# A change to a kernel

A Trainium2 kernel in raw Bass. Each change is traced through the code before it is run; then its result is given, and at the end why.

## The inputs

From the reference program:

~~~python
D_MODEL = 1024
BATCH = 1
SEQ = 2048
DEPTH = 1
DEC_BATCH = 8
DEC_SEQ = 16
PAST_LEN = 4096
CHUNK = 64
POOL_WINDOWS = (2, 4, 8, 16)
POOL_PAST = max(POOL_WINDOWS) - 1
POOL_WIDTH = D_MODEL // 4
POOL_GROUP = POOL_WIDTH // len(POOL_WINDOWS)
CONV_WIDTH = 3 * D_MODEL // 8
CONV_K = 31
SCONV_WIDTH = D_MODEL - POOL_WIDTH - CONV_WIDTH
SCONV_K = 3
MIX_WIDTH = POOL_WIDTH + CONV_WIDTH + SCONV_WIDTH
IN_WIDTH = POOL_WIDTH + 2 * CONV_WIDTH + 3 * SCONV_WIDTH
D_FF = -(-8 * D_MODEL // (3 * 256)) * 256
EPS = 1e-6
kernel_name = 'hybrid_pool_conv_streaming_step'
_drawn_inputs = setup_inputs
def setup_inputs(seed: int = 0) -> dict:
    key = jax.random.key(seed)
    ks = jax.random.split(key, 25)
    f32 = jnp.float32
    def nrm(k, shape, s):
        return jax.random.normal(k, shape, f32) * s
    D = D_MODEL
    return {
        'x_prompt': nrm(ks[0], (BATCH, SEQ, D), 1.0),
        'x_sample': nrm(ks[1], (DEC_BATCH, DEC_SEQ, D), 1.0),
        'c_prompt': nrm(ks[2], (BATCH, D), 1.0),
        'c_sample': nrm(ks[3], (DEC_BATCH, D), 1.0),
        'state_pool': nrm(ks[4], (DEPTH, DEC_BATCH, POOL_PAST, POOL_WIDTH), 1.0),
        'state_conv': nrm(ks[5], (DEPTH, DEC_BATCH, CONV_K - 1, CONV_WIDTH), 0.5),
        'state_sconv': nrm(ks[6], (DEPTH, DEC_BATCH, SCONV_K - 1, SCONV_WIDTH), 1.0),
        'w_ada': nrm(ks[7], (DEPTH, D, 6 * D), 0.5 * D ** -0.5),
        'b_ada': nrm(ks[8], (DEPTH, 6 * D), 0.02),
        'g_pre_mix': 1.0 + nrm(ks[9], (DEPTH, D), 0.05),
        'g_post_mix': 1.0 + nrm(ks[10], (DEPTH, D), 0.05),
        'g_pre_ffn': 1.0 + nrm(ks[11], (DEPTH, D), 0.05),
        'g_post_ffn': 1.0 + nrm(ks[12], (DEPTH, D), 0.05),
        'w_in': nrm(ks[13], (DEPTH, D, IN_WIDTH), D ** -0.5),
        'w_pool': nrm(ks[14], (DEPTH, len(POOL_WINDOWS), POOL_GROUP, POOL_GROUP), POOL_GROUP ** -0.5),
        's_pool': 1.0 + nrm(ks[15], (DEPTH, POOL_WIDTH), 0.05),
        'w_dw': nrm(ks[16], (DEPTH, CONV_K, CONV_WIDTH), CONV_K ** -0.5),
        'b_dw': nrm(ks[17], (DEPTH, CONV_WIDTH), 0.02),
        'ln_g': 1.0 + nrm(ks[18], (DEPTH, CONV_WIDTH), 0.05),
        'ln_b': nrm(ks[19], (DEPTH, CONV_WIDTH), 0.02),
        'w_sc': nrm(ks[20], (DEPTH, SCONV_K, SCONV_WIDTH), SCONV_K ** -0.5),
        'w_out': nrm(ks[21], (DEPTH, MIX_WIDTH, D), MIX_WIDTH ** -0.5),
        'w_gate': nrm(ks[22], (DEPTH, D, D_FF), D ** -0.5),
        'w_up': nrm(ks[23], (DEPTH, D, D_FF), D ** -0.5),
        'w_down': nrm(ks[24], (DEPTH, D_FF, D), D_FF ** -0.5),
    }
def setup_inputs(seed=0):
    import zlib
    import numpy as np
    out = dict(_drawn_inputs(seed))
    spreads = {}
    factors = {'g_post_mix': 3.474,
     'g_pre_ffn': 2.9,
     'g_post_ffn': 4.042,
     's_pool': 7.748,
     'b_dw': 8.0,
     'ln_g': 7.315,
     'ln_b': 37.401}
    for name, (base, spread) in spreads.items():
        noise = np.random.default_rng([zlib.crc32(name.encode()), seed]).standard_normal(out[name].shape)
        drawn = base * np.exp(spread * noise) if base else spread * noise
        out[name] = __import__('jax').numpy.asarray(drawn.astype(out[name].dtype))
    for name, factor in factors.items():
        out[name] = (out[name] * factor).astype(out[name].dtype)
    return out
~~~

## The kernel

This version passes the check below. Parts that the changes do not touch are left out, as marked.

~~~python
from contextlib import ExitStack
import concourse.bass as bass
from concourse import mybir
F32 = mybir.dt.float32
F32R = mybir.dt.float32r
BF16 = mybir.dt.bfloat16
ALU = mybir.AluOpType
ACT = mybir.ActivationFunctionType
P = 128
D = 1024
KD = D // P
T_SAMPLE, T_PROMPT = 128, 2048
SEQS, STEPS = 8, 16
TILES = (T_SAMPLE + T_PROMPT) // P
TB = 3
NT = [3, 2, 3, 3, 3, 3]
NB = len(NT)
T0 = [sum(NT[:b]) for b in range(NB)]
assert sum(NT) == TILES
N = TB * P
RUNS = NT[0] * P // STEPS
EPS = 1e-6
ALIGN, OPERAND = 64, 1024
ROWS = 1 + SEQS
C_PAD, STRIPS = 32, 4
BIAS = C_PAD * (STRIPS - 1) + ROWS
MOD_K = BIAS + 1
WINDOWS = (2, 4, 8, 16)
PAST = max(WINDOWS) - 1
NPOOL, NCONV, NSC = 2, 3, 3
TAPS, STAPS = 31, 3
HIST, SHIST = TAPS - 1, STAPS - 1
NMIX = NPOOL + NCONV + NSC
FF = 2816
WSUM = 512
NF = FF // P
ORDER = [("a", 0), ("g", 0), ("a", 1), ("g", 1), ("a", 2), ("g", 2), ("h", 0), ("c", 0), ("b", 0),
         ("h", 1), ("c", 1), ("b", 1), ("h", 2), ("c", 2), ("b", 2), ("x", 0), ("x", 1)]
NIN = len(ORDER)
SLOT = {"a": 0, "g": 3, "h": 6, "c": 9, "b": 12}
COL0 = {"x": 0, "a": 256, "g": 640, "h": 1024, "b": 1408, "c": 1792}
Y = [("h", 0), ("g", 0), ("g", 1), ("h", 1), ("h", 2), ("a", 0), ("a", 1), ("a", 2)]
Y_ROW = {"g": 0, "a": NPOOL, "h": NPOOL + NCONV}
HIGH = {("h", 0): ("c", 0), ("h", 1): ("c", 1), ("h", 2): ("c", 2),
        ("a", 0): ("b", 1), ("a", 1): ("b", 2), ("a", 2): ("b", 0)}
NY1 = NPOOL + NSC
RING = 6
LEAD = 4
ADA_SHIFT, ADA_HEAD, ADA_ALL = 2 * KD, 3 * KD, 6 * KD
EARLY = 6
STREAM = [("ada", n) for n in range(ADA_HEAD - 2)]
for j_ in range(NIN):
    STREAM.append(("in", 0, j_))
    if j_ < 2:
        STREAM.append(("ada", ADA_HEAD - 2 + j_))
STREAM += [("ada", n) for n in range(ADA_HEAD, ADA_ALL)]
STREAM += [("in", 1, j_) for j_ in range(EARLY)]
for c_ in range(NB):
    STREAM += [("out", c_, k_) for k_ in range(NMIX)]
    if c_ + 1 < NB:
        STREAM += [("in", c_ + 1, j_) for j_ in range(0 if c_ else EARLY, NIN)]
    if c_:
        STREAM += [("dn", c_ - 1, k_) for k_ in range(NF)]
    STREAM += [("gu", c_, m_, i_) for m_ in range(NF) for i_ in range(2)]
STREAM += [("dn", NB - 1, k_) for k_ in range(NF)]
TOTAL = len(STREAM)
UNIT = {key: n for n, key in enumerate(STREAM)}
SPLITS = []
for key_ in STREAM:
    SPLITS.append((SPLITS[-1] if SPLITS else 0) + (key_[0] != "ada"))
NORMS = [("M", 0), ("M", 1), ("F", 0)]
RES = [("mix", 0)]
for c_ in range(1, NB):
    if c_ + 1 < NB:
        NORMS.append(("M", c_ + 1))
    NORMS.append(("F", c_))
    RES += [("mix", c_), ("ffn", c_ - 1)]
RES.append(("ffn", NB - 1))
CHUNKS_AFTER = {0: [0, 1], 1: [2], 2: [3], 3: [4], 4: [5], 5: [6], 6: [7]}
STATS_AT = [14, 8, 8, 8, 8]
IN_FIRST, IN_ADA = 4, 3
IN_PROJ = [None, (6, 3), (5, 3), (5, 3), (5, 3), (5, 3)]
IN_DOWN = 3
IN_GATE_UP = [8, 5, 5, 5, 5]
HEAD = 8
ADA_PAIR = (0, 1, 0, 1, 2, 0)
C_ID, C_EPS, C_NHALF = 0, P, P + TB
C_END = C_NHALF + TB
E_ONES, E_SELP, E_SELS, E_CNT = 0, P, 2 * P, 3 * P
E_FOLD = E_CNT + NPOOL * PAST
E_END = E_FOLD + ROWS + 1
Q_G1, Q_G2, Q_SP, Q_WDW, Q_BDW, Q_LG, Q_LB, Q_WSC = 0, 8, 16, 18, 18 + 93, 114, 117, 120
Q_END = Q_WSC + 9
class Steps:
    def __init__(self, sem):
        self.sem, self.n = sem, 0
    def step(self, instruction):
        instruction.then_inc(self.sem, 1)
        self.n += 1
        return self.n
def norm(kind, b):
    return NORMS.index((kind, b))
def tiles_before_norm(q):
    return sum(NT[b] for _, b in NORMS[:q])
def loads_before_norm(q):
    return sum(NT[b] for kind, b in NORMS[:q] if kind == "M")
def tiles_before_res(r):
    return sum(NT[b] for _, b in RES[:r])
def tile_order(r):
    kind, b = RES[r]
    return [0, 1] if NT[b] == 2 else [0, 1, 2] if kind == "mix" else [2, 0, 1]
def res_tile(r, t):
    return tiles_before_res(r) + tile_order(r).index(t) + 1
def res_all(r):
    return tiles_before_res(r + 1)
def evac_count(b, j):
    return NIN * b + j + 1
def ff_count(b, m):
    return NF * b + m + 1
def stage(b, i):
    return 4 * b + i + 1
def build(nc, x_all, c_all, consts, consts_a, cols, gpost, b_ada, w_ada, w_mix, w_pool, w_gu, w_dn,
# ... lines 123 to 125 left out
    with ctx:
        def sb(name, shape, dt=F32, scope=ctx, align=ALIGN):
            return scope.enter_context(nc.sbuf_tensor(name, shape, dt, align_bytes=align))
        def sem(name):
            return ctx.enter_context(nc.semaphore(name))
# ... lines 131 to 134 left out
            raw = sb("raw", [P, RING, D], scope=under, align=OPERAND)
# ... lines 136 to 168 left out
            c_s = sb("c_s", [P, KD, C_PAD], scope=under)
# ... lines 170 to 172 left out
        G_RING = 3
        g_hi = sb("g_hi", [P, G_RING, N], F32R, align=OPERAND)
        g_lo = sb("g_lo", [P, G_RING, N], F32R, align=OPERAND)
        ps = ctx.enter_context(nc.psum_tensor("ps", [P, 8, 512], F32))
# ... lines 177 to 185 left out
        w_landed = [sem(f"w_landed{i}") for i in range(RING)]
# ... lines 187 to 201 left out
        w_used = sem("w_used")
# ... lines 203 to 235 left out
        y_v = y_all.rearrange("(n p) d -> p n d", p=P)
        def landed(n):
            return 16 * (n // RING + 1)
        def chan(ap):
            return ap.rearrange("p (k m) -> p k m", k=KD)
        def pslot(kind, j):
            return pr[:, SLOT[kind] + j, :]
        def y_low(i):
            kind, j = Y[i]
            return y_pr[:, SLOT[kind] + j, :]
        def y_high(i):
            if Y[i][0] == "g":
                return y_ws[:, Y[i][1], 0:N]
            kind, j = HIGH[Y[i]]
            return y_pr[:, SLOT[kind] + j, :]
        def mix_ps(t):
            return ps[:, 2 + 2 * t:4 + 2 * t, :].rearrange("p a n -> p (a n)")
        def gu_bank(m, i):
            return (6 if m % 2 else 0) + i
        block = ctx.enter_context(nc.Block())
        @block.sync
        def _(sp):
            def source(n):
                key = STREAM[n]
                if key[0] == "ada":
                    return w_ada[key[1]]
                if key[0] == "in":
                    return w_mix[key[2]]
                if key[0] == "out":
                    return w_mix[NIN + key[2]]
                if key[0] == "gu":
                    return w_gu[2 * key[2] + key[3]]
                return w_dn[key[2]]
            def load(*key):
                n = UNIT[key]
                if n >= RING:
                    sp.wait_ge(w_used, n - RING + 1)
                sp.dma_start(raw[:, n % RING, :], source(n)).then_inc(w_landed[n % RING], 16)
            def load_x(b):
                for t in range(NT[b]):
                    sp.dma_start(xt[:, t, :], x_v[:, T0[b] + t, :]).then_inc(x_landed, 16)
            def load_res(src, b):
                for t in range(NT[b]):
                    sp.dma_start(xr[:, t, :], src[:, T0[b] + t, :]).then_inc(res_landed, 16)
            def store(dst, kind, b):
                sp.wait_ge(res_tiles, res_all(RES.index((kind, b))))
                sp.dma_start(dst[:, T0[b]:T0[b] + NT[b], :], xr[:, 0:NT[b], :]).then_inc(stored, 16)
            def wait_stored(kind, b):
                sp.wait_ge(stored, 16 * (RES.index((kind, b)) + 1))
            sp.dma_start(c_sb[:, :, :], c_all).then_inc(c_landed, 16)
            for n in range(RING):
                load("ada", n)
            load_x(0)
            sp.dma_start(con[:, :], consts).then_inc(const_landed, 16)
            sp.dma_start(col[:, :], cols).then_inc(const_landed, 16)
            sp.dma_start(mod[BIAS:MOD_K, :, :], b_ada[:, 0:3]).then_inc(bias_landed[0], 16)
            sp.dma_start(con_a[:, :], consts_a).then_inc(const_landed, 16)
            for n in range(RING, ADA_HEAD - 2):
                load("ada", n)
            sp.dma_start(u_s[:, :, 0:SEQS, :], st_conv).then_inc(state_landed, 16)
            sp.dma_start(su_s[:, :, 0:SEQS, :], st_sconv).then_inc(state_landed, 16)
            sp.dma_start(xa_s[:, :, :, :], st_pool).then_inc(state_landed, 16)
            for j in range(NIN):
                load("in", 0, j)
                if j < 2:
                    load("ada", ADA_HEAD - 2 + j)
                if j == 2:
                    sp.wait_ge(t_full, KD)
                    load_x(1)
                if j == 4:
                    sp.wait_ge(cols_full, 1)
                    sp.dma_start(mod[BIAS:MOD_K, 0:2, :], b_ada[:, 3:5]).then_inc(bias_landed[1], 16)
                    for i, dst in enumerate((gate1, gate2)):
                        sp.dma_start(dst[:, :], gpost[i:i + 1, :].to_broadcast([P, D])).then_inc(gpost_landed, 16)
                if j == 6:
                    sp.wait_ge(w_pool_zeroed, 1)
                    for g in range(len(WINDOWS)):
                        h = 64 * (g % 2)
                        sp.dma_start(w_pl[h:h + 64, g // 2, h:h + 64], w_pool[g]).then_inc(w_pool_landed, 16)
                if j == 10:
                    load_res(x_v, 0)
            for n in range(ADA_HEAD, ADA_ALL):
                load("ada", n)
                if n == 5 * KD:
                    sp.wait_ge(gates_full, 2)
                    sp.dma_start(mod[BIAS:MOD_K, 2:3, :], b_ada[:, 5:6]).then_inc(bias_landed[2], 16)
            for j in range(EARLY):
                load("in", 1, j)
            def store_states(last):
                b = NB - 1 if last else 0
                sp.wait_ge(z_ready, NCONV * (b + 1))
                sp.wait_ge(pooled_ready, NPOOL * (b + 1))
                sp.wait_ge(yc_ready, NSC * (b + 1))
                n = NT[b] * P
                for src, dst in (((xa[:, :, n:n + PAST], o_pool_p), (u[:, :, n:n + HIST], o_conv_p),
                                  (su[:, :, n:n + SHIST], o_sconv_p)) if last else
                                 ((xa_s[:, :, :, :], o_pool_s), (u_s[:, :, 0:SEQS, :], o_conv_s),
                                  (su_s[:, :, 0:SEQS, :], o_sconv_s))):
                    sp.dma_start(dst, src).then_inc(states_stored, 16)
            for c in range(NB):
                for k in range(NMIX):
                    load("out", c, k)
                if c + 1 < NB:
                    for j in range(0 if c else EARLY, NIN):
                        load("in", c + 1, j)
                        if c == 0 and j == EARLY + 2:
                            store_states(False)
# ... lines 343 to 348 left out
                if c:
                    for k in range(NF):
                        load("dn", c - 1, k)
                        if c == NB - 1 and k == 11:
                            store(x1_v, "mix", c)
# ... lines 354 to 357 left out
                for m in range(NF):
                    for i in range(2):
                        load("gu", c, m, i)
                    if m == 4 and c + 2 < NB:
                        sp.wait_ge(t_full, KD * (norm("F", c) + 1))
# ... lines 363 to 372 left out
                    if m == 15 and c == NB - 2:
                        store_states(True)
            for k in range(NF):
                load("dn", NB - 1, k)
            r = RES.index(("ffn", NB - 1))
            for t in tile_order(r):
                sp.wait_ge(res_tiles, res_tile(r, t))
                sp.dma_start(y_v[:, T0[NB - 1] + t, :], xr[:, t, :]).then_inc(stored, 16)
            sp.wait_ge(states_stored, 16 * 6)
            sp.wait_ge(stored, 16 * (len(RES) - 1 + NT[NB - 1]))
        @block.tensor
        def _(pe):
            def mm(out, lhsT, rhs, start, stop):
                return nc.tensor.matmul(out, lhsT, rhs, start=start, stop=stop, skip_group_check=True)
            def wait_split(n):
                pe.wait_ge(w_lo, SPLITS[n])
            def ada_unit(i):
                n, g, k = UNIT["ada", i], i // KD, i % KD
                pair = ADA_PAIR[g]
                if k == 0 and g in (2, 3):
                    pe.wait_ge(ada_read, g - 1)
                elif k == 0 and g == 4:
                    pe.wait_ge(mod_ready, 2)
                    pe.wait_ge(gates_made, 1)
                elif k == 0 and g == 5:
                    pe.wait_ge(ada_read, 3)
                    pe.wait_ge(gates_made, 2)
                pe.wait_ge(w_landed[n % RING], landed(n))
                for h in range(2):
                    w = slice(512 * h, 512 * h + 512)
                    strip = C_PAD * (k % STRIPS)
                    last = nc.tensor.matmul(ps[strip:strip + C_PAD, 2 + 2 * pair + h, :], c_s[:, k, :],
                                            raw[:, n % RING, w], start=k < STRIPS, stop=k >= KD - STRIPS,
                                            tile_position=(0, strip), skip_group_check=True)
                last.then_inc(w_used, 1)
            def ada_columns(bank):
                for i in range(2):
                    for k in range(KD):
                        o = (i * KD + k) * (ROWS + 1)
                        last = mm(ps[:, bank, o:o + ROWS + 1], mod[:, i, k * P:(k + 1) * P],
                                  con_a[0:MOD_K, E_FOLD:E_FOLD + ROWS + 1], True, True)
                last.then_inc(cols_full, 1)
            def gate_rows(i, bank):
                e = E_SELP if i % 2 else E_SELS
                for h in range(2):
                    last = mm(ps[:, bank + h, :], con_a[0:MOD_K, e:e + P], mod[:, 2, 512 * h:512 * h + 512], True, True)
                last.then_inc(gates_full, 1)
            def transposes(q, k):
                if k == 0:
                    pe.wait_ge(xn_ready, q + 1)
                if k >= 2:
                    pe.wait_ge(t_read, KD * q + k - 1)
                for t in range(NT[NORMS[q][1]]):
                    last = nc.tensor.transpose(ps[:, k % 2, t * P:(t + 1) * P], xt[:, t, k * P:(k + 1) * P], ident)
                last.then_inc(t_full, 1)
            def by_columns(n, out, q, w, wait_h):
                s = n % RING
                w_h, w_l = chan(whi[:, s, :]), chan(wlo[:, s, :])
                for k in range(KD):
                    if wait_h:
                        pe.wait_ge(h_lo_ready, KD * q + k + 1)
                    mm(out, w_h[:, k, :], h_hi[:, k, 0:w], k == 0, False)
                    mm(out, w_h[:, k, :], h_lo[:, k, 0:w], False, False)
                    last = mm(out, w_l[:, k, :], h_hi[:, k, 0:w], False, k == KD - 1)
                last.then_inc(w_used, 1)
            def project(b, j):
                n, q, w = UNIT["in", b, j], norm("M", b), NT[b] * P
                if j >= 2:
                    pe.wait_ge(evac_done, evac_count(b, j - 2))
                elif b == 1:
                    pe.wait_ge(t_read, KD * (q + 1))
                else:
                    pe.wait_ge(t_read, KD * q + KD - 1 + j)
                wait_split(n)
                by_columns(n, ps[:, j % 2, 0:w], q, w, j == 0)
            def by_rows(n, high, low, first, end, nt, r, ff=None):
                s = n % RING
                for t in range(nt):
                    if first and r is not None and t < NT[RES[r][1]]:
# ... lines 452 to 456 left out
                    for st, mv, one, two in ((high, whi, first, False), (high, wlo, False, False),
                                             (low, whi, False, end)):
                        for h in range(2):
                            w = slice(512 * h, 512 * h + 512)
                            last = mm(ps[:, 2 + 2 * t + h, :], st[:, c], mv[:, s, w], one, two)
                last.then_inc(w_used, 1)
            def mix_out(c, k):
                n, r = UNIT["out", c, k], RES.index(("mix", c))
                pe.wait_ge(y_lo_ready, NMIX * c + k + 1)
                if k == 0 and c == 0:
                    pe.wait_ge(gates_made, 4)
                wait_split(n)
                by_rows(n, y_high(k), y_low(k), k == 0, k == NMIX - 1, NT[c], r - 1 if r else None,
                        c - 1 if c else None)
            def down(b, k):
                n, r = UNIT["dn", b, k], RES.index(("ffn", b))
                at = NF * b + k
                pe.wait_ge(g_lo_ready, at + 1)
                wait_split(n)
                by_rows(n, g_hi[:, at % G_RING, :], g_lo[:, at % G_RING, :], k == 0, k == NF - 1, NT[b], r - 1, b)
            def gate_up(b, m):
                q, w = norm("F", b), NT[b] * P
                for i in range(2):
                    n = UNIT["gu", b, m, i]
                    if m >= 2:
                        pe.wait_ge(g_ready if i else silu_ready, ff_count(b, m - 2))
                    elif m == 0:
                        pe.wait_ge(t_read, KD * q + KD - 1 + i)
                    elif i == 0:
                        pe.wait_ge(res_tiles, res_tile(RES.index(("ffn", b - 1)), NT[b - 1] - 1) if b
                                   else res_all(0))
                    wait_split(n)
                    by_columns(n, ps[:, gu_bank(m, i), 0:w], q, w, m == 0 and i == 0)
            def statistics(b, i):
                w = NT[b] * P
                out = ps[:, 2 + i, 0:w]
                if i < NPOOL:
                    if b == 0 and i == 0:
                        pe.wait_ge(w_pool_landed, 16 * len(WINDOWS))
                        pe.wait_ge(ada_read, 6)
                        pe.wait_ge(mod_ready, 4)
                    pe.wait_ge(pooled_ready, NPOOL * b + i + 1)
                    last = mm(out, w_pl[:, i, :], pslot("g", i)[:, 0:w], True, True)
                elif i == 2:
                    pe.wait_ge(z_ready, NCONV * (b + 1))
                    for j in range(NCONV):
                        last = mm(out, ones, pslot("a", j)[:, 0:w], j == 0, j == NCONV - 1)
                else:
                    pe.wait_ge(zsq_ready, NCONV * (b + 1))
                    for j in range(NCONV):
                        last = mm(out, ones, pslot("b", j)[:, 0:w], j == 0, j == NCONV - 1)
                last.then_inc(stage_full, 1)
            pe.wait_ge(c_ready, 1)
            for i in range(ADA_SHIFT):
                ada_unit(i)
            pe.wait_ge(const_landed, 48)
            transposes(0, 0)
            transposes(0, 1)
            ada_unit(ADA_SHIFT)
            ada_unit(ADA_SHIFT + 1)
            pe.wait_ge(bias_landed[0], 16)
            pe.wait_ge(ada_read, 2)
            ada_columns(6)
            ada_unit(ADA_SHIFT + 2)
            for k in range(2, KD):
                transposes(0, k)
                if k % 2:
                    ada_unit(ADA_SHIFT + 2 + k // 2)
            for j in range(NIN):
                project(0, j)
                if j < 2:
                    ada_unit(ADA_HEAD - 2 + j)
            pe.wait_ge(ada_read, 3)
            gate_rows(0, 6)
            for i in range(ADA_HEAD, ADA_ALL):
                ada_unit(i)
                if i == ADA_HEAD + 1:
                    pe.wait_ge(evac_done, evac_count(0, NIN - 1))
                if i < 5 * KD and i % 2:
                    transposes(1, (i - ADA_HEAD) // 2)
                if i == 4 * KD - 1:
                    gate_rows(1, 2)
                if i == 5 * KD + 3:
                    pe.wait_ge(bias_landed[1], 16)
                    pe.wait_ge(ada_read, 5)
                    ada_columns(4)
            for i in range(3):
                statistics(0, i)
            project(1, 0)
            project(1, 1)
            statistics(0, 3)
            project(1, 2)
            pe.wait_ge(bias_landed[2], 16)
            gate_rows(2, 6)
            project(1, 3)
            pe.wait_ge(gates_made, 3)
            gate_rows(3, 6)
            project(1, 4)
# ... lines 555 to 590 left out
        def _(act):
            own = Steps(act_step)
            def high(n):
                s = n % RING
                act.wait_ge(w_landed[s], landed(n))
                nc.scalar.activation(whi[:, s, :], raw[:, s, :], ACT.Copy).then_inc(w_hi, 1)
            def ahead(*key):
                n = UNIT[key] + LEAD
                if n < TOTAL and STREAM[n][0] != "ada":
                    high(n)
# ... lines 601 to 614 left out
            def x_normalise(q, t):
                kind, b = NORMS[q]
                if t == 0:
                    act.wait_ge(x_rstd, q + 1)
                    if kind == "F":
                        act.wait_ge(t_full, KD * q)
                src = xt if kind == "M" else xr
                i = nc.scalar.activation(xt[:, t, :], src[:, t, :], ACT.Copy, scale=rstd_x[:, t:t + 1])
                if t == NT[b] - 1:
                    i.then_inc(xn_ready, 1)
            def mix_squares(kind, b):
                r = RES.index((kind, b))
                act.wait_ge(w_used, UNIT[("out", b, NMIX - 1) if kind == "mix" else ("dn", b, NF - 1)] + 1)
                for i, t in enumerate(tile_order(r)):
                    if tiles_before_res(r) + i:
                        act.wait_ge(mix_ssq, tiles_before_res(r) + i)
                    nc.scalar.activation(junk[:, :], mix_ps(t), ACT.Square, scale=D ** -0.5, accum_out=ssq_m[:, t:t + 1])\
                        .then_inc(mix_ssq, 1)
# ... lines 633 to 645 left out
            def h_split(q, k):
                w = NT[NORMS[q][1]] * P
                act.wait_ge(t_read, KD * q + k + 1)
                nc.scalar.activation(h_hi[:, k, 0:w], h_f[:, k % 2, 0:w], ACT.Copy).then_inc(h_hi_ready, 1)
            def evacuate(b, j):
                kind, c = ORDER[j]
                w = NT[b] * P
                act.wait_ge(w_used, UNIT["in", b, j] + 1)
                src = ps[:, j % 2, 0:w]
                if kind != "x":
                    dst = early[:, j, :] if b == 1 and j < EARLY else pslot(kind, c)[:, 0:w]
                    i = nc.scalar.activation(dst, src, ACT.Sigmoid if kind == "g" else ACT.Copy)
                elif b == 0:
                    act.wait_ge(state_landed, 48)
                    own.step(nc.scalar.activation(
                        xa_s[:, c, :, PAST:], src[:, 0:P].rearrange("p (s t) -> p s t", s=SEQS), ACT.Copy))
                    i = nc.scalar.activation(xa[:, c, PAST:PAST + w - P], src[:, P:], ACT.Copy)
                else:
                    i = nc.scalar.activation(xa[:, c, PAST:PAST + w], src, ACT.Copy)
                i.then_inc(evac_done, 1)
            def pooled_out(b, c):
                w = NT[b] * P
                act.wait_ge(stage_full, stage(b, c))
                nc.scalar.activation(pslot("g", c)[:, 0:w], ps[:, 2 + c, 0:w], ACT.Copy,
                                     scale=col[:, Q_SP + c:Q_SP + c + 1]).then_inc(stage_read, 1)
            def mean_out(b):
                w = NT[b] * P
                act.wait_ge(stage_full, stage(b, 2))
                nc.scalar.activation(pslot("g", 2)[:, 0:w], ps[:, 4, 0:w], ACT.Copy, scale=1.0 / (NCONV * P))\
                    .then_inc(stage_read, 1)
            def centred_squares(b):
                w = NT[b] * P
                for j in range(NCONV):
                    act.wait_ge(zc_ready, NCONV * b + j + 1)
                    nc.scalar.activation(pslot("b", j)[:, 0:w], pslot("a", j)[:, 0:w], ACT.Square).then_inc(zsq_ready, 1)
            def var_out(b):
                w = NT[b] * P
                act.wait_ge(stage_full, stage(b, 3))
                r, v = pslot("b", 0)[:, 0:w], pslot("g", 2)[:, 0:w]
                nc.scalar.activation(v, ps[:, 5, 0:w], ACT.Identity, scale=1.0 / (NCONV * P), bias=eps)\
                    .then_inc(stage_read, 1)
                act.wait_ge(stage_read, stage(b, 3))
                at = own.step(nc.scalar.activation(r, v, ACT.Ln))
                act.wait_ge(act_step, at)
                nc.scalar.activation(r, r, ACT.Exp, scale=-0.5).then_inc(seed_ready, 1)
            def y_split(b, i):
                kind, c = Y[i]
                w = NT[b] * P
                if kind == "g":
                    act.wait_ge(stage_read, stage(b, c))
                    act.wait_ge(pooled_ready, NPOOL * (b + 1))
                elif kind == "h":
                    act.wait_ge(yc_ready, NSC * b + c + 1)
                else:
                    act.wait_ge(yb_ready, NCONV * b + c + 1)
                nc.scalar.activation(y_high(i)[:, 0:w], pslot(kind, c)[:, 0:w], ACT.Copy).then_inc(y_hi_ready, 1)
            def conformer_out(b):
                w = NT[b] * P
                for j in range(NCONV):
                    act.wait_ge(zn_ready, NCONV * b + j + 1)
                    nc.scalar.activation(pslot("a", j)[:, 0:w], pslot("a", j)[:, 0:w], ACT.Silu,
                                         scale=col[:, Q_LG + j:Q_LG + j + 1],
                                         bias=col[:, Q_LB + j:Q_LB + j + 1]).then_inc(yb_ready, 1)
                for i in range(NY1, NMIX):
                    y_split(b, i)
            def hidden_high(b, k):
                at = NF * b + k
                act.wait_ge(g_ready, at + 1)
                if at >= G_RING:
                    b0, k0 = divmod(at - G_RING, NF)
                    act.wait_ge(w_used, UNIT["dn", b0, k0] + 1)
                w = NT[b] * P
                nc.scalar.activation(g_hi[:, at % G_RING, 0:w], g_f[:, k, 0:w], ACT.Copy).then_inc(g_hi_ready, 1)
            act.wait_ge(c_landed, 16)
            act.wait_ge(pad_zeroed, 1)
            nc.scalar.activation(c_s[:, :, 0:ROWS], c_sb[:, :, :], ACT.Silu).then_inc(c_ready, 1)
            def ada_out(g):
                act.wait_ge(w_used, UNIT["ada", KD * g + KD - 1] + 1)
                if g >= 3:
                    act.wait_ge(*((gates_full, 2) if g == 5 else (cols_full, 1)))
                nc.scalar.activation(mod[0:BIAS, g % 3, :], mix_ps(ADA_PAIR[g])[0:BIAS, :], ACT.Copy)\
                    .then_inc(ada_read, 1)
            for t in range(NT[0]):
                x_square(0, t)
            for t in range(NT[0]):
                x_normalise(0, t)
            ada_out(0)
            ada_out(1)
            for k in range(KD):
                modulate(0, k)
                h_split(0, k)
                if k == 0:
                    for i in range(ADA_SHIFT + 3):
                        ahead("ada", i)
                elif k == 2:
                    for i in range(ADA_SHIFT + 3, ADA_HEAD - 2):
                        ahead("ada", i)
            for j in range(NIN):
                ahead("in", 0, j)
                if j < 2:
                    ahead("ada", ADA_HEAD - 2 + j)
                evacuate(0, j)
                if j == 2:
                    ada_out(2)
                if j == 8:
                    for t in range(NT[1]):
                        x_square(1, t)
                if j == 10:
                    for t in range(NT[1]):
                        x_normalise(1, t)
            for i in range(ADA_HEAD, ADA_ALL):
                ahead("ada", i)
                if i < 5 * KD and i % 2:
                    modulate(1, (i - ADA_HEAD) // 2)
                    h_split(1, (i - ADA_HEAD) // 2)
                if i % KD == KD - 1:
                    ada_out(i // KD)
# ... lines 763 to 779 left out
            for c in range(NB):
                for k in range(NMIX):
                    ahead("out", c, k)
                    if 0 < c < NB - 1:
                        for ch in CHUNKS_AFTER.get(k, []):
                            modulate(norm("M", c + 1), ch)
                            h_split(norm("M", c + 1), ch)
                    elif c and k >= NMIX - 2:
                        hidden_high(c - 1, k - (NMIX - 2))
                if c + 1 < NB:
# ... lines 790 to 824 left out
                for m in range(NF):
                    for i in range(2):
                        ahead("gu", c, m, i)
                    if c and m == 0:
                        mix_squares("ffn", c - 1)
                    act.wait_ge(w_used, UNIT["gu", c, m, 0] + 1)
                    if m >= 2:
                        act.wait_ge(g_ready, ff_count(c, m - 2))
# ... lines 833 to 864 left out
        def _(pool):
            steps = Steps(pool_step)
            def rstd(ssq, out, t0, t1, done):
                w, n = slice(t0, t1), t1 - t0
                at = steps.step(nc.gpsimd.tensor_tensor(ssq[:, w], ssq[:, w], con[:, C_EPS:C_EPS + n], ALU.add))
                pool.wait_ge(pool_step, at)
                nc.gpsimd.tensor_tensor(out[:, w], ssq[:, w], con[:, C_NHALF:C_NHALF + n], ALU.pow)\
                    .then_inc(done, 1)
            def x_rstds(kind, b):
                q = norm(kind, b)
                pool.wait_ge(x_ssq, tiles_before_norm(q + 1))
                rstd(ssq_x, rstd_x, 0, NT[b], x_rstd)
            def mix_rstds(kind, b):
                r = RES.index((kind, b))
                first = tile_order(r)[0]
                pool.wait_ge(mix_ssq, tiles_before_res(r) + 1)
                rstd(ssq_m, rstd_m, first, first + 1, mix_rstd)
                pool.wait_ge(mix_ssq, res_all(r))
                rest = (1, NT[b]) if first == 0 else (0, first)
                rstd(ssq_m, rstd_m, *rest, mix_rstd)
            nc.gpsimd.memset(c_s[:, :, :], 0.0).then_inc(pad_zeroed, 1)
            nc.gpsimd.memset(w_pl[:, :, :], 0.0).then_inc(w_pool_zeroed, 1)
            pool.wait_ge(const_landed, 48)
# ... lines 888 to 898 left out
        def _(dve):
            own = Steps(vec_step)
            def after(at):
                if at is not None:
                    dve.wait_ge(vec_step, at)
            tt = nc.vector.tensor_tensor
            stt = nc.vector.scalar_tensor_tensor
            def seqs(ap):
                return ap.rearrange("p (s t) -> p s t", s=SEQS)
            def low(n):
                s = n % RING
                dve.wait_ge(w_hi, SPLITS[n])
                tt(wlo[:, s, :], raw[:, s, :], whi[:, s, :].bitcast(F32), ALU.subtract).then_inc(w_lo, 1)
            def ahead(*key):
                n = UNIT[key] + LEAD
                if n < TOTAL and STREAM[n][0] != "ada":
                    low(n)
            def columns(i, bank):
                dve.wait_ge(cols_full, i + 1)
                src = ps[:, bank, 0:2 * KD * (ROWS + 1)].rearrange("p (n m) -> p n m", m=ROWS + 1)
                dst = shsc[:, 2 * i:2 * i + 2, :, :].rearrange("p i k r -> p (i k) r")
                after(own.step(nc.vector.tensor_copy(dst, src[:, :, 0:ROWS])))
                tt(dst, dst, src[:, :, ROWS:ROWS + 1].to_broadcast([P, 2 * KD, ROWS]), ALU.add).then_inc(mod_ready, 1)
                g0 = (Q_G1, Q_G2)[i]
                dve.wait_ge(mod_ready, (1, 3)[i])
                stt(shsc[:, 2 * i + 1, :, :], shsc[:, 2 * i + 1, :, :], 1.0,
                    col[:, g0:g0 + KD].unsqueeze(2).to_broadcast([P, KD, ROWS]), ALU.add, ALU.mult)\
                    .then_inc(mod_ready, 1)
            def gate(i, bank):
                dve.wait_ge(gates_full, i + 1)
                src = ps[:, bank:bank + 2, :].rearrange("p a n -> p (a n)")
                dst, by = ((gate1_first, gate1), (gate1, gate1), (gate2_first, gate2), (gate2, gate2))[i]
                tt(dst[:, :], src, by[:, :], ALU.mult).then_inc(gates_made, 1)
# ... lines 932 to 944 left out
            def h_rest(q, k):
                w = NT[NORMS[q][1]] * P
                dve.wait_ge(h_hi_ready, KD * q + k + 1)
                tt(h_lo[:, k, 0:w], h_f[:, k % 2, 0:w], h_hi[:, k, 0:w].bitcast(F32), ALU.subtract)\
                    .then_inc(h_lo_ready, 1)
            def hidden_low(b, k):
                at, w = NF * b + k, NT[b] * P
                s = at % G_RING
                dve.wait_ge(g_hi_ready, at + 1)
                tt(g_lo[:, s, 0:w], g_f[:, k, 0:w], g_hi[:, s, 0:w].bitcast(F32), ALU.subtract).then_inc(g_lo_ready, 1)
# ... lines 955 to 957 left out
                def scaled(i, t):
                    if i < 2:
                        dve.wait_ge(mix_rstd, 2 * r + 1 + i)
                    by = (gate1_first if kind == "mix" else gate2_first) if b == 0 and t == 0 else \
                        (gate1 if kind == "mix" else gate2)
                    return own.step(stt(mix_ps(t), mix_ps(t), rstd_m[:, t:t + 1], by[:, :], ALU.mult, ALU.mult))
# ... lines 964 to 971 left out
            def mixing(b):
# ... lines 973 to 977 left out
                def raw_in(kind, j):
                    if b == 1 and (kind, j) in ORDER[:EARLY]:
                        return early[:, ORDER.index((kind, j)), :]
                    return pslot(kind, j)[:, 0:w]
                def runs(ap):
                    return ap.rearrange("p (s t) -> p s t", t=STEPS) if first else ap
                def tokens(kind, j):
                    return runs(pslot(kind, j)[:, 0:w])
                def conv_in(j, k):
                    return u_s[:, j, :, k:k + STEPS] if first else u[:, j, k:k + w]
                def short_in(j, k):
                    return su_s[:, j, :, k:k + STEPS] if first else su[:, j, k:k + w]
                def keep_history(buf, j, n_hist, src=None):
                    own.step(nc.vector.tensor_copy(buf[:, j, 0:n_hist], buf[:, j, np_:np_ + n_hist] if src is None else src))
# ... lines 992 to 1102 left out
                if b:
                    dve.wait_ge(w_used, UNIT["out", b - 1, NMIX - 1] + 1)
                for k in range(HEAD):
                    at0 = tap(0, k, at0)
# ... lines 1107 to 1138 left out
            def advance(mixer, count):
                for _ in range(count):
                    next(mixer, None)
            def finish(mixer):
                for _ in mixer:
                    pass
            def centre(b):
                w = NT[b] * P
                dve.wait_ge(stage_read, stage(b, 2))
                for j in range(NCONV):
                    z = pslot("a", j)[:, 0:w]
                    tt(z, z, pslot("g", 2)[:, 0:w], ALU.subtract).then_inc(zc_ready, 1)
            def y_rest(b, i0, i1):
                w = NT[b] * P
                for i in range(i0, i1):
                    dve.wait_ge(y_hi_ready, NMIX * b + i + 1)
                    tt(y_low(i)[:, 0:w], pslot(*Y[i])[:, 0:w], y_high(i)[:, 0:w].bitcast(F32), ALU.subtract)\
                        .then_inc(y_lo_ready, 1)
            def normalise(b):
                w = NT[b] * P
                dve.wait_ge(seed_ready, b + 1)
                r, v, e = (pslot(*x)[:, 0:w] for x in (("b", 0), ("g", 2), ("b", 1)))
                after(own.step(tt(e, v, r, ALU.mult)))
                after(own.step(tt(e, e, r, ALU.mult)))
                after(own.step(nc.vector.tensor_scalar(e, e, -0.5, 1.5, ALU.mult, ALU.add)))
                after(own.step(tt(r, r, e, ALU.mult)))
                for j in range(NCONV):
                    z = pslot("a", j)[:, 0:w]
                    tt(z, z, r, ALU.mult).then_inc(zn_ready, 1)
            for zero in (xa[:, :, 0:PAST], u_s[:, :, SEQS, 0:HIST], u_s[:, :, SEQS + 1, 0:HIST - STEPS],
                         su_s[:, :, SEQS, 0:SHIST]):
                nc.vector.memset(zero, 0.0).then_inc(hist_zeroed, 1)
            dve.wait_ge(const_landed, 48)
            columns(0, 6)
            modulate_samples(0, 0)
            for k in range(KD):
                if k + 1 < KD:
                    modulate_samples(0, k + 1)
                h_rest(0, k)
                if k == 2:
                    for i in range(ADA_SHIFT + 3):
                        ahead("ada", i)
                elif k == 5:
                    for i in range(ADA_SHIFT + 3, ADA_HEAD - 2):
                        ahead("ada", i)
            dve.wait_ge(hist_zeroed, 4)
            dve.wait_ge(state_landed, 48)
            dve.wait_ge(gpost_landed, 32)
            mixer = mixing(0)
            for j in range(NIN):
                ahead("in", 0, j)
                if j < 2:
                    ahead("ada", ADA_HEAD - 2 + j)
                if j >= 2:
                    advance(mixer, IN_FIRST)
            for i in range(ADA_HEAD, 5 * KD + 4):
                ahead("ada", i)
                if i == ADA_HEAD:
                    gate(0, 6)
                elif i == 4 * KD:
                    gate(1, 2)
                advance(mixer, IN_ADA)
                if i < 5 * KD and i % 2:
                    h_rest(1, (i - ADA_HEAD) // 2)
            columns(1, 4)
            finish(mixer)
            ahead("ada", ADA_ALL - 4)
            ahead("ada", ADA_ALL - 3)
            centre(0)
            ahead("ada", ADA_ALL - 2)
            y_rest(0, 0, NY1)
            ahead("ada", ADA_ALL - 1)
            ahead("in", 1, 0)
            normalise(0)
# ... lines 1213 to 1220 left out
            for c in range(NB):
                for k in range(NMIX):
                    ahead("out", c, k)
                    if 0 < c < NB - 1:
                        for ch in CHUNKS_AFTER.get(k, []):
                            h_rest(norm("M", c + 1), ch)
                    elif c and k >= NMIX - 2:
                        hidden_low(c - 1, k - (NMIX - 2))
                mixer = mixing(c + 1) if c + 1 < NB else None
# ... lines 1230 to 1258 left out
                for m in range(NF):
# ... lines 1260 to 1279 left out
                    dve.wait_ge(silu_ready, ff_count(c, m))
                    dve.wait_ge(w_used, UNIT["gu", c, m, 1] + 1)
                    tt(g_f[:, m, 0:w], ps[:, gu_bank(m, 1), 0:w], s_buf[:, m % 2, 0:w], ALU.mult).then_inc(g_ready, 1)
                    if c + 1 == NB and m >= NF - 2:
                        hidden_low(c, m - (NF - 2))
# ... lines 1285 to 1290 left out
def kernel(x_prompt, x_sample, c_prompt, c_sample, state_pool, state_conv, state_sconv,
# ... lines 1292 to 1297 left out
    def c(a):
        return np.ascontiguousarray(a)
    def channel_cols(a):
        n, ch = a.shape
        return a.T.reshape(ch // P, P, n).transpose(1, 0, 2)
# ... lines 1303 to 1326 left out
    def stationary_units(w):
        return w.reshape(KD, P, -1, P).transpose(2, 1, 0, 3).reshape(-1, P, D)
# ... lines 1329 to 1335 left out
    def state_cols(a):
        bb, rows, ch = a.shape
        a = a.transpose(2, 0, 1).reshape(ch // P, P, bb, rows).transpose(1, 0, 2, 3)
        return np.concatenate([a, np.zeros((P, ch // P, bb, STEPS), a.dtype)], axis=3)
# ... lines 1340 to 1348 left out
    aps = [nc.dram_tensor(f"in_{k}", v.shape, F32, kind="ExternalInput").ap() for k, v in ins.items()]
    aps += [nc.dram_tensor(f"out_{k}", s, F32, kind="ExternalOutput").ap() for k, s in outs.items()]
    aps.append(nc.dram_tensor("x1_all", (TILES * P, D), F32, kind="Internal").ap())
    build(nc, *aps)
    r = run_bass_kernel_spmd(nc, [{f"in_{k}": v for k, v in ins.items()}], core_ids=[0]).results[0]
    def state_rows(a, seqs):
        a = a.reshape(P, a.shape[1], seqs, -1)
        return c(a.transpose(2, 3, 1, 0).reshape(1, seqs, a.shape[3], -1))
# ... lines 1357 to 1361 left out
~~~

## The check

Each version is built for the chip and then run in the instruction-level simulator with its race detector on. The run must end, and the outputs must be finite and agree with the reference within bounds. A version can fail by a data race, a semaphore race, a deadlock, NaN or inf, wrong values, a read of memory that it has not written, or a refusal by the build. The simulator fills memory that was never written with NaN and refuses most reads of bytes that still belong to an earlier tile.

## Change 1, to the kernel above

~~~diff
--- before.py
+++ after.py
@@ -48,11 +48,9 @@
 LEAD = 4
 ADA_SHIFT, ADA_HEAD, ADA_ALL = 2 * KD, 3 * KD, 6 * KD
 EARLY = 6
-STREAM = [("ada", n) for n in range(ADA_HEAD - 2)]
+STREAM = [("ada", n) for n in range(ADA_HEAD)]
 for j_ in range(NIN):
     STREAM.append(("in", 0, j_))
-    if j_ < 2:
-        STREAM.append(("ada", ADA_HEAD - 2 + j_))
 STREAM += [("ada", n) for n in range(ADA_HEAD, ADA_ALL)]
 STREAM += [("in", 1, j_) for j_ in range(EARLY)]
 for c_ in range(NB):
@@ -290,15 +288,13 @@
             sp.dma_start(col[:, :], cols).then_inc(const_landed, 16)
             sp.dma_start(mod[BIAS:MOD_K, :, :], b_ada[:, 0:3]).then_inc(bias_landed[0], 16)
             sp.dma_start(con_a[:, :], consts_a).then_inc(const_landed, 16)
-            for n in range(RING, ADA_HEAD - 2):
+            for n in range(RING, ADA_HEAD):
                 load("ada", n)
             sp.dma_start(u_s[:, :, 0:SEQS, :], st_conv).then_inc(state_landed, 16)
             sp.dma_start(su_s[:, :, 0:SEQS, :], st_sconv).then_inc(state_landed, 16)
             sp.dma_start(xa_s[:, :, :, :], st_pool).then_inc(state_landed, 16)
             for j in range(NIN):
                 load("in", 0, j)
-                if j < 2:
-                    load("ada", ADA_HEAD - 2 + j)
                 if j == 2:
                     sp.wait_ge(t_full, KD)
                     load_x(1)
@@ -386,25 +382,26 @@
                 return nc.tensor.matmul(out, lhsT, rhs, start=start, stop=stop, skip_group_check=True)
             def wait_split(n):
                 pe.wait_ge(w_lo, SPLITS[n])
-            def ada_unit(i):
-                n, g, k = UNIT["ada", i], i // KD, i % KD
-                pair = ADA_PAIR[g]
-                if k == 0 and g in (2, 3):
+            def ada_units(q):
+                g, k0 = STRIPS * q // KD, STRIPS * q % KD
+                if k0 == 0 and g in (2, 3):
                     pe.wait_ge(ada_read, g - 1)
-                elif k == 0 and g == 4:
+                elif k0 == 0 and g == 4:
                     pe.wait_ge(mod_ready, 2)
                     pe.wait_ge(gates_made, 1)
-                elif k == 0 and g == 5:
+                elif k0 == 0 and g == 5:
                     pe.wait_ge(ada_read, 3)
                     pe.wait_ge(gates_made, 2)
-                pe.wait_ge(w_landed[n % RING], landed(n))
                 for h in range(2):
-                    w = slice(512 * h, 512 * h + 512)
-                    strip = C_PAD * (k % STRIPS)
-                    last = nc.tensor.matmul(ps[strip:strip + C_PAD, 2 + 2 * pair + h, :], c_s[:, k, :],
-                                            raw[:, n % RING, w], start=k < STRIPS, stop=k >= KD - STRIPS,
-                                            tile_position=(0, strip), skip_group_check=True)
-                last.then_inc(w_used, 1)
+                    for i in range(STRIPS):
+                        n, strip = UNIT["ada", STRIPS * q + i], C_PAD * i
+                        if h == 0:
+                            pe.wait_ge(w_landed[n % RING], landed(n))
+                        last = nc.tensor.matmul(ps[strip:strip + C_PAD, 2 + 2 * ADA_PAIR[g] + h, :], c_s[:, k0 + i, :],
+                                                raw[:, n % RING, 512 * h:512 * h + 512], start=k0 == 0,
+                                                stop=k0 + STRIPS == KD, tile_position=(0, strip), skip_group_check=True)
+                        if h:
+                            last.then_inc(w_used, 1)
             def ada_columns(bank):
                 for i in range(2):
                     for k in range(KD):
@@ -507,36 +504,32 @@
                         last = mm(out, ones, pslot("b", j)[:, 0:w], j == 0, j == NCONV - 1)
                 last.then_inc(stage_full, 1)
             pe.wait_ge(c_ready, 1)
-            for i in range(ADA_SHIFT):
-                ada_unit(i)
+            for q in range(ADA_SHIFT // STRIPS):
+                ada_units(q)
             pe.wait_ge(const_landed, 48)
             transposes(0, 0)
             transposes(0, 1)
-            ada_unit(ADA_SHIFT)
-            ada_unit(ADA_SHIFT + 1)
+            ada_units(4)
             pe.wait_ge(bias_landed[0], 16)
             pe.wait_ge(ada_read, 2)
             ada_columns(6)
-            ada_unit(ADA_SHIFT + 2)
             for k in range(2, KD):
                 transposes(0, k)
-                if k % 2:
-                    ada_unit(ADA_SHIFT + 2 + k // 2)
+            ada_units(5)
             for j in range(NIN):
                 project(0, j)
-                if j < 2:
-                    ada_unit(ADA_HEAD - 2 + j)
             pe.wait_ge(ada_read, 3)
             gate_rows(0, 6)
-            for i in range(ADA_HEAD, ADA_ALL):
-                ada_unit(i)
-                if i == ADA_HEAD + 1:
+            for q in range(ADA_HEAD // STRIPS, ADA_ALL // STRIPS):
+                ada_units(q)
+                if q == 6:
                     pe.wait_ge(evac_done, evac_count(0, NIN - 1))
-                if i < 5 * KD and i % 2:
-                    transposes(1, (i - ADA_HEAD) // 2)
-                if i == 4 * KD - 1:
+                if q < 10:
+                    transposes(1, 2 * (q - 6))
+                    transposes(1, 2 * (q - 6) + 1)
+                if q == 7:
                     gate_rows(1, 2)
-                if i == 5 * KD + 3:
+                if q == 10:
                     pe.wait_ge(bias_landed[1], 16)
                     pe.wait_ge(ada_read, 5)
                     ada_columns(4)
@@ -740,10 +733,10 @@
                 elif k == 2:
                     for i in range(ADA_SHIFT + 3, ADA_HEAD - 2):
                         ahead("ada", i)
+            ahead("ada", ADA_HEAD - 2)
+            ahead("ada", ADA_HEAD - 1)
             for j in range(NIN):
                 ahead("in", 0, j)
-                if j < 2:
-                    ahead("ada", ADA_HEAD - 2 + j)
                 evacuate(0, j)
                 if j == 2:
                     ada_out(2)
@@ -1185,10 +1178,10 @@
             dve.wait_ge(state_landed, 48)
             dve.wait_ge(gpost_landed, 32)
             mixer = mixing(0)
+            ahead("ada", ADA_HEAD - 2)
+            ahead("ada", ADA_HEAD - 1)
             for j in range(NIN):
                 ahead("in", 0, j)
-                if j < 2:
-                    ahead("ada", ADA_HEAD - 2 + j)
                 if j >= 2:
                     advance(mixer, IN_FIRST)
             for i in range(ADA_HEAD, 5 * KD + 4):
~~~

### Trace

1. The diff, hunk by hunk.
 - `STREAM`: ada 0..23 become contiguous. ada 22 and 23 no longer sit after in(0,0) and in(0,1). `UNIT` and `SPLITS` follow.
 - sync: the load order is altered in the same way. The three state DMAs now come after load ada 23. Ring `raw`, `w_landed` and `w_used` are touched.
 - tensor: `ada_unit(i)` becomes `ada_units(q)`, four units at a time, with h outside and the strips inside. It touches banks 2..7 and `w_used`.
 - tensor main line: groups 4 and 5 and groups 6..11 replace single units. Transposes of norm 1 go in pairs. `gate_rows(1, 2)` sits at q=7 and `ada_columns(4)` at q=10.
 - scalar and vector: `ahead` for ada 22 and 23 moves out of the `NIN` loop to just before it.

2. New positions. ada 0..23 are units 0..23, in(0,j) is 24+j (24..40), ada 24..47 are 41..64, and in(1,0) is 65. The old list also held 41 entries before ada 24, so everything from 41 on is unchanged. `SPLITS[24]` = 1, `SPLITS[25]` = 2, `SPLITS[26]` = 3.

3. Does the sync issue order match `STREAM`? Loads 0..5, then 6..23, then in 24..40, then ada 41..64. They match, so slot n % 6 and `landed(n)` agree. Slot 0 at n=24 gives 16*5 = 80, the fifth load there (0, 6, 12, 18, 24).

4. Can a group of four starve in a ring of six? The group takes n..n+3 and raises `w_used` only in the h=1 pass. Load n+3 waits for `w_used >= n + 3 - 6 + 1` = n-2, and n units are already done. At q=0, units 0..3 need no wait. At q=4, load 19 wants 14 and 16 are done. At q=6 (units 41..44), load 44 wants 39 and 41 are done. At q=11 (61..64), load 64 wants 59 and 61 are done. No starvation.

5. Is a slot released too early? `if h: last.then_inc(w_used, 1)` is on unit i's second matmul, and its h=0 matmul was issued before that. The Trainium skill's TensorE page states that matmuls start and complete in program order, so the increment covers both reads of `raw[:, n % RING, :]`. Units rise one by one within the h=1 pass, so the count keeps its meaning. The landing wait is made at h=0 and holds for h=1.

6. Index arithmetic. `STRIPS * q // KD` parses as (4q)//8: q=0 gives g 0, k0 0; q=1 gives 0, 4; q=5 gives 2, 4; q=11 gives 5, 4. `start=k0 == 0` covers k 0..3 and `stop` covers k 4..7, the old values. Strip 32*i equals 32*(k % 4), because k0 is 0 or 4.

7. Do the open groups disturb each other's bits? Four strips of one bank start back to back. Each writes 32 partitions, one quadrant, and the skill's PSUM page says `first_mm` clears only the bank × the written quadrants. All sit at row tile 0 and differ in column tile only, and different column tiles may share a bank. Each strip × bank gets one start and one accumulate, so sums are the same.

8. Bank reuse with the waits that moved.
 - q=4 (g=2, banks 2,3) waits `ada_read` 1, meaning `ada_out(0)` has read them. `ada_out(1)` reads 4,5 meanwhile.
 - q=6 (g=3, banks 4,5) waits `ada_read` 2.
 - q=8 (g=4, banks 6,7) waits `mod_ready` 2 and `gates_made` 1, so vector's reads of bank 6 and of 6,7 are finished.
 - q=10 (g=5, banks 2,3) waits `ada_read` 3 and `gates_made` 2.
 - `gate_rows(1, 2)` at q=7 writes 2,3 after `pe.wait_ge(ada_read, 3)`. `ada_columns(4)` at q=10 waits `ada_read` 5, so `ada_out(3)` is past banks 4,5.
 All of these waits survived.

9. Start-up, a possible cycle: `ada_units(5)` now follows all transposes of norm 0, while scalar wants early in-weights. At k=2 scalar runs `ahead` for ada 19, 20, 21: unit 23 is ada (nothing), then `high(24)` and `high(25)`. Their loads need `w_used` 19 and 20. `ada_units(4)` has given 20 before transposes(0,2), so neither depends on group 5. `high(26)` would need 21, but it comes from `ahead("ada", ADA_HEAD - 2)` after the k loop. By then tensor has issued all eight transposes and reaches group 5. That closes the tight point exactly.

10. Vector at k=5: `low(24)` and `low(25)` wait `w_hi` 1 and 2, supplied by scalar at k=2. Then it waits `gpost_landed` 32 and `state_landed` 48 before `low(26)`. Do those wait on vector's later work? States follow load 23 (`w_used` 18). The gpost DMAs follow load 28 (`w_used` 23), `t_full` 8 and `cols_full` 1. Group 5 gives 24 without any `w_lo`, and `ada_columns(6)` is earlier. No cycle.

11. First projections. project(0,0) waits `w_lo` 1, project(0,1) waits 2, and project(0,2) waits 3 plus `evac_done` 1. Scalar issues high 26, 27 and 28 (load 28 wants 23), then `evacuate(0, 0)` wants 25 = unit 24 done. `high(29)` wants 24, `high(30)` wants 25. The order 24, 25, 26, ... is the same on both engines, so `SPLITS` counts name the right unit. `ada_out(2)` wants 24, already reached.

12. Could `w_landed` be met by another load? Load n+6 is issued only after `w_used` n+1, and tensor's pass over n follows the split by scalar. Only one load per slot is in flight.

13. Transposes in pairs. After q=6, `evac_done` 17 frees banks 0,1, and transposes(1,0) and (1,1) go. At q=7, (1,2) waits `t_read` 9 and (1,3) waits 10. Scalar supplies modulate(1,0) at i=25 and modulate(1,1) at i=27, and nothing between needs group 8. At i=31 scalar does modulate(1,3), then `ada_out(3)`, which wants `w_used` 49 = units through 48; group 7 ran before those transposes. At q=9, (1,7) waits 14, from modulate(1,5) at i=35. `ada_out(4)` wants 57, given by group 9.

14. Vector: `gate(1, 2)` at i=32 follows h_rest(1,3) and waits `gates_full` 2, signalled after transposes(1,3) at q=7. Vector owes tensor nothing later by then. The bodies of `modulate` and most of `mixing` are not printed, but the relative order of their calls is unchanged.

15. Sync's wait at ada 40: load 57 wants 52, group 8 gives 53. Then `gates_full` 2 is from q=7, before group 10 needs ada 41..43. `bias_landed[1]` was issued at in j=4. Nothing here closes a loop.

16. Names: no `ada_unit` call remains in the printed code. Operands keep their shapes, [128, 32] stationary and 512 columns moving, so the build sees nothing new, and no space is added.

17. Weighing: no fault was found. The riskiest spot is group 5's move behind the transposes against scalar's `high(24)` and `high(25)`. It is closed by `ada_units(4)` lifting `w_used` to 20, and by `high(26)` coming only after the k loop. The forecast is a pass.

Verdict before the run: it passes the check (chance of passing: 94 in 100).

### Result

The version passed the check. It also gave the right result on a Trainium2 chip.

## Why change 1 passed

A near version deadlocked:

~~~text
DeadlockException: Deadlock detected!
simulate(): machine quiescent with 57 timeline(s) still parked — deadlock:
  core 0 I-110: parked on SemWait { wait: SyncWait { sync_type: semaphore, id: 129, ant_name: Some("w_used"), wait_mode: sem_ge_imm, wait_value: Some(21), wait_reg: None }, receive_overhead_ns: 0 }
  core 0 I-1471: parked on SemWait { wait: SyncWait { sync_type: semaphore, id: 134, ant_name: Some("t_read"), wait_mode: sem_ge_imm, wait_value: Some(4), wait_reg: None }, receive_overhead_ns: 29 }
~~~

From that version to this one:

~~~diff
--- before.py
+++ after.py
@@ -732,6 +732,8 @@
                         ahead("ada", i)
                 elif k == 2:
-                    for i in range(ADA_SHIFT + 3, ADA_HEAD):
+                    for i in range(ADA_SHIFT + 3, ADA_HEAD - 2):
                         ahead("ada", i)
+            ahead("ada", ADA_HEAD - 2)
+            ahead("ada", ADA_HEAD - 1)
             for j in range(NIN):
                 ahead("in", 0, j)
@@ -1171,5 +1173,5 @@
                         ahead("ada", i)
                 elif k == 5:
-                    for i in range(ADA_SHIFT + 3, ADA_HEAD):
+                    for i in range(ADA_SHIFT + 3, ADA_HEAD - 2):
                         ahead("ada", i)
             dve.wait_ge(hist_zeroed, 4)
@@ -1177,4 +1179,6 @@
             dve.wait_ge(gpost_landed, 32)
             mixer = mixing(0)
+            ahead("ada", ADA_HEAD - 2)
+            ahead("ada", ADA_HEAD - 1)
             for j in range(NIN):
                 ahead("in", 0, j)
~~~

The tightest place is the start. `ada_units(5)` now runs after the whole norm 0 transpose loop, so inside that loop `w_used` stands at 20. Scalar must keep serving that loop, because `pe.wait_ge(t_read, KD * q + k - 1)` makes each transpose follow an earlier chunk. On scalar, the line that keeps this safe is `for i in range(ADA_SHIFT + 3, ADA_HEAD - 2):` at k=2; vector has the same bound at k=5. Scalar's line asks for units 24 and 25, whose loads want `w_used` 19 and 20. Unit 26 is asked for only by `ahead("ada", ADA_HEAD - 2)` after the k loop.

The near version ran to `ADA_HEAD` there, so scalar reached `high(26)` at k=2. Load 26 waits for 26 - 6 + 1 = 21, which is the first parked wait. Scalar had handled chunks 0, 1 and 2, so `t_read` was likely 3. `transposes(0, 5)` waits for 4, which is the second parked wait, and group 5, which would give 21, stands behind it. The rule comes from the code and the message. In the kernel before, the k=2 calls reached only unit 24, whose load wanted 19, and `ada_unit(ADA_SHIFT + 2)` had already supplied it.

The trace in hindsight. The forecast was right. Step 9 decided it: 20 before the loop, 19 and 20 wanted inside, and 21 only after it. The near version's message shows the wait for 21, unmet while a `t_read` wait of the loop was parked; the other counts come from the code.

Step 12 is false for part of the stream. "tensor's pass over n follows the split by scalar" holds only for units outside ada. Ada units have no split, and `pe.wait_ge(w_landed[n % RING], landed(n))` is what protects them. Its conclusion stands.

Steps 9, 13 and 14 relied on unprinted bodies: where `modulate` raises `t_read`, and what `mixing` waits for. The pass settles the doubts about cycles in steps 10, 13 and 15 for the simulator, and the reported chip run gave the right result.

To carry over. When matmul groups that free ring slots move behind a loop served by another engine, compute for each prefetch inside that loop the `w_used` value its load wants, and compare it with the count reached before the loop.
